# A change to a kernel

A Trainium2 kernel in Tile. Each change is traced through the code before it is run; then its result is given, and at the end why.

## The inputs

From the reference program:

~~~python
D_MODEL = 1024
BATCH = 1
SEQ = 512
DEPTH = 2
GRID_W = 64
CTX_LEN = 256
N_MIXERS = 2
N_CONV_LAYERS = (DEPTH + N_MIXERS - 1) // N_MIXERS
N_ATTN_LAYERS = DEPTH // N_MIXERS
HEAD_DIM = 128
N_HEADS = D_MODEL // HEAD_DIM
N_KV_HEADS = N_HEADS // 4
GQA_GROUP = N_HEADS // N_KV_HEADS
QKV_DIM = (N_HEADS + 2 * N_KV_HEADS) * HEAD_DIM
ROPE_THETA = 10000.0
ROPE_FREQS = HEAD_DIM // 4
Q_BLOCK = 128
D_FF = 2816
CONV_WIDTH = 3
N_SUBLAYERS = 3
N_MOD = 3
NORM_EPS = 1e-6
MACARON_WEIGHT = 0.5
kernel_name = "hybrid_conv_gqa_macaron_dit"
_drawn_inputs = setup_inputs
def setup_inputs(seed: int = 0) -> dict:
    key = jax.random.key(seed)
    ks = jax.random.split(key, 20)
    d, f = D_MODEL, D_FF
    nrm = jax.random.normal
    return {
        "x": nrm(ks[0], (BATCH, SEQ, d), jnp.float32),
        "c": nrm(ks[1], (BATCH, d), jnp.float32),
        "ctx": nrm(ks[2], (BATCH, CTX_LEN, d), jnp.float32),
        "c_ctx": nrm(ks[3], (d,), jnp.float32),
        "ada_w": nrm(ks[4], (DEPTH, d, N_SUBLAYERS * N_MOD * d), jnp.float32) * (0.5 * d ** -0.5),
        "ada_b": nrm(ks[5], (DEPTH, N_SUBLAYERS * N_MOD * d), jnp.float32) * 0.02,
        "norm_g": 1.0 + 0.02 * nrm(ks[6], (DEPTH, N_SUBLAYERS, d), jnp.float32),
        "final_g": 1.0 + 0.02 * nrm(ks[7], (d,), jnp.float32),
        "ffn_w_in": nrm(ks[8], (DEPTH, 2, d, 2 * f), jnp.float32) * d ** -0.5,
        "ffn_w_out": nrm(ks[9], (DEPTH, 2, f, d), jnp.float32) * f ** -0.5,
        "conv_w_in": nrm(ks[10], (N_CONV_LAYERS, d, 3 * d), jnp.float32) * d ** -0.5,
        "conv_w": nrm(ks[11], (N_CONV_LAYERS, CONV_WIDTH, d), jnp.float32) * CONV_WIDTH ** -0.5,
        "conv_w_out": nrm(ks[12], (N_CONV_LAYERS, d, d), jnp.float32) * d ** -0.5,
        "attn_w_qkv": nrm(ks[13], (N_ATTN_LAYERS, d, QKV_DIM), jnp.float32) * d ** -0.5,
        "attn_q_g": 1.0 + 0.02 * nrm(ks[14], (N_ATTN_LAYERS, HEAD_DIM), jnp.float32),
        "attn_k_g": 1.0 + 0.02 * nrm(ks[15], (N_ATTN_LAYERS, HEAD_DIM), jnp.float32),
        "attn_w_o": nrm(ks[16], (N_ATTN_LAYERS, N_HEADS * HEAD_DIM, d), jnp.float32) * (N_HEADS * HEAD_DIM) ** -0.5,
    }
def setup_inputs(seed=0):
    import zlib
    import numpy as np
    out = dict(_drawn_inputs(seed))
    spreads = {}
    factors = {'ctx': 5.278, 'norm_g': 4.064, 'final_g': 2.861, 'attn_q_g': 8.0, 'attn_k_g': 8.0}
    for name, (base, spread) in spreads.items():
        noise = np.random.default_rng([zlib.crc32(name.encode()), seed]).standard_normal(out[name].shape)
        drawn = base * np.exp(spread * noise) if base else spread * noise
        out[name] = __import__('jax').numpy.asarray(drawn.astype(out[name].dtype))
    for name, factor in factors.items():
        out[name] = (out[name] * factor).astype(out[name].dtype)
    return out
~~~

## The kernel

This version passes the check below. Parts that the changes do not touch are left out, as marked.

~~~python
import numpy as np
from contextlib import ExitStack, contextmanager
import concourse.bass as bass
import concourse.tile as tile
from concourse import mybir
from concourse._compat import with_exitstack
from concourse.masks import make_identity
F32 = mybir.dt.float32
F32R = mybir.dt.float32r
BF16 = mybir.dt.bfloat16
AF = mybir.ActivationFunctionType
ALU = mybir.AluOpType
AX = mybir.AxisListType
PSUM = bass.MemoryType.PSUM
P = 128
D = 1024
KC = D // P
F = 2816
FC = F // P
NL = 512
NX = 256
NT = NL + NX
HEADS = 8
KVH = 2
HD = 128
EPS = 1e-6
GRID_W = 64
ROPE_THETA = 10000.0
NF = HD // 4
FFN_PARTS = (5, 5, 4, 4, 4)
CONV_PARTS = (4, 4)
ATTN_PARTS = (4, 4)
LAT, CTX = 0, 1
BOTH = ((LAT, 0, NL), (CTX, NL, NX))
HALVES = ((LAT, 0, NL // 2), (LAT, NL // 2, NL // 2))
ORDERED = {mybir.EngineType.PE, mybir.EngineType.SP}
BOOT_ORDERED = {mybir.EngineType.DVE, mybir.EngineType.Activation}
LN_EXP = "natural_log_exp_and_others"
@with_exitstack
def backbone(ctx: ExitStack, tc: tile.TileContext, a: dict, out: bass.AP):
    nc = tc.nc
    act, dve, pe = nc.scalar, nc.vector, nc.tensor
    const = ctx.enter_context(tc.tile_pool(name="const", bufs=1))
    xp = ctx.enter_context(tc.tile_pool(name="xp", bufs=1))
    tmp = ctx.enter_context(tc.tile_pool(name="tmp", bufs=4))
    wp = ctx.enter_context(tc.tile_pool(name="wp", bufs=3))
    def ctile(name, shape, dt=F32):
        return const.tile(shape, dt, name=name, tag=name)
    def cload(name, shape, eng=nc.scalar):
        t = ctile("c_" + name, shape)
        eng.dma_start(t, a[name])
        return t
    bank = {}
    @contextmanager
    def psum(**tags):
        with ExitStack() as st:
            for tag, n in tags.items():
                pool = st.enter_context(tc.tile_pool(name=f"ps{tag}", bufs=n, space=PSUM))
                for t in tag:
                    bank[t] = pool, tag
            yield
    def ptile(name, shape=(P, 512)):
        pool, tag = bank[name]
        return pool.tile(list(shape), F32, name=f"ps_{name}", tag=tag)
    cvec = ctile("cvec", [P, KC, 2])
    nc.sync.dma_start(cvec, a["cvec"])
    ada_b = cload("ada_b", [P, 2, 9, KC])
    norm_g = cload("norm_g", [P, 2, 3, KC])
    fin_g = cload("final_g", [P, KC])
    conv_k = cload("conv_w", [P, 3, KC])
    q_g = cload("attn_q_g", [P, 2])
    k_g = cload("attn_k_g", [P, 2])
    ones_r = ctile("ones_r", [P, P], F32R)
    dve.memset(ones_r.bitcast(F32), 1.0)
    pick = ctile("pick", [P, 2 * HEADS], F32R)
    dve.memset(pick.bitcast(F32), 0.0)
    dve.memset(pick[:, HEADS : HEADS + 1].bitcast(F32), 1.0)
    ones_b = ctile("ones_b", [P, 1], BF16)
    dve.memset(ones_b, 1.0)
    eps_t = {}
    for dim in (D, HD):
        eps_t[dim] = ctile(f"eps{dim}", [P, 1])
        dve.memset(eps_t[dim], EPS * dim / P)
    ident = ctile("ident", [P, P])
    make_identity(nc, ident)
    mods = [ctile(f"mods{i}", [P, 9, KC, 2]) for i in range(2)]
    scl = ctile("scl", [P, KC, 2])
    gat = ctile("gat", [P, KC, 2])
    stream = []
    def out_items(w, k0, npart):
        per = 4 if 4 * npart <= 2 * KC else 2
        for m0 in range(0, KC, per):
            stream.append((w[:, m0 : m0 + per, k0 : k0 + npart, :], per, npart))
    def w_list():
        for i in range(2):
            for s in range(3):
# ... lines 97 to 109 left out
                else:
                    b = 2 * i + (s // 2)
                    f0 = 0
                    for npart in FFN_PARTS:
                        for f in range(f0, f0 + npart):
                            stream.append((a["ffn_w_in"][b, f], 2, KC))
                        out_items(a["ffn_w_out"][b], f0, npart)
                        f0 += npart
    w_list()
    prepped = []
    def w_prep(n):
        src, nu, kc = stream[n]
        raw = wp.tile([P, 2 * D], F32, name=f"raw{n}", tag="raw", bufs=2)
        raw = raw[:, : nu * kc * P].rearrange("p (u k c) -> p u k c", u=nu, c=P)
        nc.sync.dma_start(raw, src)
        units = []
        per = KC // kc
        for u0 in range(0, nu, per):
            w = min(per, nu - u0)
            th, tl = (wp.tile([P, D], F32R, name=f"w{z}{n}_{u0}", tag="w" + z, bufs=6) for z in "hl")
            th, tl = (t[:, : w * kc * P].rearrange("p (u k c) -> p u k c", u=w, c=P) for t in (th, tl))
            act.activation(th, raw[:, u0 : u0 + w], AF.Copy)
            dve.tensor_tensor(out=tl, in0=raw[:, u0 : u0 + w], in1=th.bitcast(F32), op=ALU.subtract)
            units += [(th[:, u], tl[:, u]) for u in range(w)]
        prepped.append(units)
    nused = [0]
    def w_ahead(k):
        while len(prepped) < min(nused[0] + k, len(stream)):
            w_prep(len(prepped))
    def w_get(ahead=2):
        w_ahead(ahead)
        units = prepped[nused[0]]
        prepped[nused[0]] = None
        nused[0] += 1
        return units
    def split(dsth, dstl, src):
        act.activation(dsth, src, AF.Copy)
        dve.tensor_tensor(out=dstl, in0=src, in1=dsth.bitcast(F32), op=ALU.subtract)
    silu_c = ctile("silu_c", [P, KC, 2])
    ada_tasks = []
    ada_done = set()
    def ada_setup():
        act.activation(silu_c, cvec, AF.Sigmoid)
        dve.tensor_mul(silu_c, silu_c, cvec)
    def ada_put(i, hm, src_ps, nv):
        ks = slice(4 * (hm % 2), 4 * (hm % 2) + 4)
        for v in range(nv):
            dve.tensor_tensor(out=mods[i][:, hm // 2, ks, v], in0=src_ps[:, :, v], in1=ada_b[:, i, hm // 2, ks], op=ALU.add)
        ada_done.add((i, hm))
    boot_slots = [0]
    def ada_direct(gp, i, hm):
        ps = ptile("B")
        loaded = []
        for k in range(KC):
            n = boot_slots[0] % 10
            boot_slots[0] += 1
            w = gp.tile([P, 512], F32, name=f"adw{hm}_{k}", tag=f"g{'hl'[n % 2]}{n // 2}")
            nc.sync.dma_start(w, a["ada_w"][i, hm, :, k, :])
            loaded.append(w)
        for k, w in enumerate(loaded):
            pe.matmul(ps[:2, :], silu_c[:, k, :], w, start=(k == 0), stop=(k == KC - 1))
            yield
        row = tmp.tile([P, NL], F32, name=f"adr{hm}", tag="t")
        dve.tensor_copy(row[:2, :512], ps[:2, :])
        pt = ptile("S", (P, 4, 2))
        for j in range(4):
            pe.transpose(pt[:, j, :], row[:2, j * P : (j + 1) * P], ident[:2, :2])
        ada_put(i, hm, pt, 2)
    def ada_task(i, hm, nv):
        st = {}
        def step(q):
            def run():
                if q == 0:
                    st["acc"] = apool.tile([P, 2, 512], F32, name=f"acc{i}_{hm}", tag="acc")
                acc = st["acc"]
                w = apool.tile([P, 2, 512], F32, name=f"aw{i}_{hm}_{q}", tag="aw", bufs=2)
                nc.scalar.dma_start(w, a["ada_w"][i, hm, :, 2 * q : 2 * q + 2, :])
                for k in range(2):
                    for v in range(nv):
                        sc = silu_c[:, 2 * q + k, v : v + 1]
                        if q == 0 and k == 0:
                            dve.tensor_scalar_mul(acc[:, v, :], w[:, k, :], sc)
                        else:
                            dve.scalar_tensor_tensor(out=acc[:, v, :], in0=w[:, k, :], scalar=sc, in1=acc[:, v, :], op0=ALU.mult, op1=ALU.add)
            return run
        def cut(v):
            acc = st["acc"][:, v, :]
            st["pieces"] = []
            for n in range(3):
                pc = apool.tile([P, 512], BF16, name=f"pc{i}_{hm}_{v}_{n}", tag=f"pc{n}")
                st["pieces"].append(pc)
                act.activation(pc, acc, AF.Copy)
                if n < 2:
                    dve.tensor_tensor(out=acc, in0=acc, in1=pc, op=ALU.subtract)
        def fin(v):
            if v == 0:
                st["pt"] = ptile("S", (P, 4, 2))
            for j in range(4):
                for n, pc in enumerate(st["pieces"]):
                    pe.matmul(st["pt"][:, j, v : v + 1], pc[:, j * P : (j + 1) * P], ones_b, start=(n == 0), stop=(n == 2))
        steps = [(False, step(q)) for q in range(3)]
        steps.append((False, lambda: (step(3)(), cut(0))))
        if nv == 1:
            steps.append((True, lambda: (fin(0), ada_put(i, hm, st["pt"], 1))))
        else:
            steps.append((True, lambda: (fin(0), cut(1))))
            steps.append((True, lambda: (fin(1), ada_put(i, hm, st["pt"], 2))))
        return steps
    def bg(n=1):
        for q in range(n):
            if ada_tasks and not (q and ada_tasks[0][0]):
                ada_tasks.pop(0)[1]()
    def mod_groups(i, m):
        return 1 if (i == 1 and m >= 5) else 2
    def ada_need(i, m):
        while not {(i, 2 * m), (i, 2 * m + 1)} <= ada_done:
            ada_tasks.pop(0)[1]()
    x_lat = xp.tile([P, KC, NL], F32, name="xl", tag="xl")
    xl = [x_lat[:, m, :] for m in range(KC)]
    ssq = xp.tile([P, NT], F32, name="ssq", tag="ssq")
    xc = [xp.tile([P, NX], F32, name=f"xc{m}", tag=f"xc{m}") for m in range(KC)]
    hh, hl = [None] * KC, [None] * KC
    def xs(m, off, n):
        return xl[m][:, off : off + n] if off < NL else xc[m]
    def sq_add(m, off, n):
        sl = ssq[:, off : off + n]
        if m == 0:
            act.activation(sl, xs(m, off, n), AF.Square)
        else:
            t = tmp.tile([P, NL], F32, name="sq", tag="t")
            act.activation(t[:, :n], xs(m, off, n), AF.Square)
            dve.tensor_add(sl, sl, t[:, :n])
    def preload_ln_exp():
        tc.keep_in_program_order(act.preload_act_table_set(LN_EXP))
    def rsqrt(r, ps, rows, n, dim):
        y = tmp.tile([P, NL], F32, name="y", tag="t")[:rows, :n]
        act.activation(y, ps, AF.Ln, scale=1.0 / dim)
        act.activation(y, y, AF.Exp, scale=-0.5)
        dve.tensor_mul(r, y, y)
        dve.scalar_tensor_tensor(out=r, in0=ps, scalar=-0.5 / dim, in1=r, op0=ALU.mult, op1=ALU.mult)
        dve.scalar_tensor_tensor(out=r, in0=r, scalar=1.5, in1=y, op0=ALU.add, op1=ALU.mult)
    def parts_of(src, n, dim):
        th = tmp.tile([P, NL], F32R, name="th", tag="th", bufs=1)[:, :n]
        tl = tmp.tile([P, NL], F32R, name="tl", tag="tl", bufs=1)[:, :n]
        act.activation(th, src, AF.Identity, bias=eps_t[dim])
        dve.scalar_tensor_tensor(out=tl, in0=src, scalar=eps_t[dim], in1=th.bitcast(F32), op0=ALU.add, op1=ALU.subtract)
        return th, tl
    def rstd_of(th, tl, n, dim, r):
        ps = ptile("S")[:, :n]
        pe.matmul(ps, ones_r, th, start=True, stop=False)
        pe.matmul(ps, ones_r, tl, start=False, stop=True)
        rsqrt(r, ps, P, n, dim)
    def scale_vec(i, s, ks=slice(0, KC)):
        for v in range(mod_groups(i, 3 * s + 1)):
            dve.scalar_tensor_tensor(out=scl[:, ks, v], in0=mods[i][:, 3 * s + 1, ks, v], scalar=1.0, in1=norm_g[:, i, s, ks], op0=ALU.add, op1=ALU.mult)
    def gate_vec(i, s, half):
        ada_need(i, 3 * s + 2)
        nv = mod_groups(i, 3 * s + 2)
        dve.tensor_scalar_mul(gat[:, :, :nv], mods[i][:, 3 * s + 2, :, :nv], 0.5 if half else 1.0)
    def norm_parts(grp):
        v, off, n = grp
        return parts_of(ssq[:, off : off + n], n, D)
    def norm_rstd(grp, th, tl):
        v, off, n = grp
        r = tmp.tile([P, NL], F32, name="r", tag="r", bufs=2)[:, :n]
        rstd_of(th, tl, n, D, r)
        return r
    def norm_mod(i, s, grp, r, ks=range(KC)):
        v, off, n = grp
        def low(m, t, hs):
            dve.scalar_tensor_tensor(out=hl[m][:, off : off + n], in0=t, scalar=mods[i][:, 3 * s, m, v : v + 1], in1=hs.bitcast(F32), op0=ALU.add, op1=ALU.subtract)
        late = None
        for m in ks:
            if off == 0:
                if m % 2 == 0:
                    pair = xp.tile([P, 2, NT], F32R, name=f"h{m // 2}", tag=f"h{m // 2}")
                    hh[m], hh[m + 1] = pair[:, 0, :], pair[:, 1, :]
                hl[m] = xp.tile([P, NT], F32R, name=f"hl{m}", tag=f"hl{m}")
            t = tmp.tile([P, NL], F32, name="t", tag="t")[:, :n]
            hs = hh[m][:, off : off + n]
            dve.scalar_tensor_tensor(out=t, in0=xs(m, off, n), scalar=scl[:, m, v : v + 1], in1=r, op0=ALU.mult, op1=ALU.mult)
            act.activation(hs, t, AF.Identity, bias=mods[i][:, 3 * s, m, v : v + 1])
            if late:
                low(*late)
            late = m, t, hs
        low(*late)
    def mm3(ps, wh, wl, xh, xl, first, last):
        pe.matmul(ps, wh, xh, start=first, stop=False)
        pe.matmul(ps, wh, xl, start=False, stop=False)
        pe.matmul(ps, wl, xh, start=False, stop=last)
    def banks(grp, count, own=False):
        v, off, n = grp
        got = []
        tag = "A" if off == 0 else "B"
        if n == 512 or own:
            return [ptile(tag) for _ in range(count)]
        for c in range(0, count, 2):
            t = ptile(tag, (P, 2, 256))
            got += [t[:, 0, :], t[:, 1, :]][: count - c]
        return got
    def project(grp, units, ps, interleave=False, mid=None, hooks={}):
        v, off, n = grp
        up = list(zip(units, ps))
        order = [(k, q) for k in range(KC) for q in up] if interleave else [(k, q) for q in up for k in range(KC)]
        for q, (k, ((wh, wl), p)) in enumerate(order):
            hook = hooks.get(q, mid if 2 * q == len(order) else None)
            if hook:
                hook()
            mm3(p[:, :n], wh[:, k, :], wl[:, k, :], hh[k][:, off : off + n], hl[k][:, off : off + n], k == 0, k == KC - 1)
    pending = []
    results = []
    def settle():
        if pending:
            pending.pop(0)()
    def out_steps(groups, gh, gl, npart, after):
        def run(grp, m0, units):
            v, off, n = grp
            ps = banks(grp, 2)
            for (wh, wl), p in zip(units, ps):
                for f in range(npart):
                    mm3(p[:, :n], wh[:, f, :], wl[:, f, :], gh[f][:, off : off + n], gl[f][:, off : off + n], f == 0, f == npart - 1)
            for u, p in enumerate(ps):
                x = xs(m0 + u, off, n)
                dve.scalar_tensor_tensor(out=x, in0=p[:, :n], scalar=gat[:, m0 + u, v : v + 1], in1=x, op0=ALU.mult, op1=ALU.add)
        held = []
        m0 = 0
        while m0 < KC:
            units = w_get()
            for u0 in range(0, len(units), 2):
                run(groups[0], m0 + u0, units[u0 : u0 + 2])
                if after:
                    held.append((m0 + u0, units[u0 : u0 + 2]))
                    sq_add(m0 + u0, *groups[0][1:])
                    sq_add(m0 + u0 + 1, *groups[0][1:])
# ... lines 344 to 361 left out
            def squares():
                if after is not final:
                    for m in range(KC):
                        sq_add(m, *groups[1][1:])
                pending.append(lambda parts=norm_parts(groups[1]): after(groups[1], parts))
            pending.append(squares)
    def out_phase(*args):
        for _ in out_steps(*args):
            pass
    def gated(gp, count, name):
        return ([gp.tile([P, NT], F32R, name=f"{name}{z}{f}", tag=f"g{z}{f}") for f in range(count)] for z in "hl")
    def ffn(gp, i, s, groups, after, boot=None):
        gh, gl = gated(gp, max(FFN_PARTS), "g")
        def tail(grp, f, ps, pinned=False):
            v, off, n = grp
            t = tmp.tile([P, NL], F32, name="sg", tag="t")[:, :n]
            sig = act.activation(t, ps[0][:, :n], AF.Sigmoid)
            if pinned:
                tc.keep_in_program_order(sig)
            dve.tensor_mul(t, t, ps[0][:, :n])
            dve.tensor_mul(t, t, ps[1][:, :n])
            split(gh[f][:, off : off + n], gl[f][:, off : off + n], t)
        for pi, npart in enumerate(FFN_PARTS):
            f = 0
            while f < npart:
                cnt = 2 if (pi == 0 and f == 0) else 1
                units = [w_get(1 if boot else 2) for _ in range(cnt)]
                rate = 2 if (i, s, pi) == (0, 0, 0) else 1
                for grp in groups:
                    if boot:
                        ps = [banks(grp, 4)]
                        ps = [ps[0][:2], ps[0][2:]]
                        project(grp, units[0] + units[1], ps[0] + ps[1], interleave=True, hooks=boot)
                        boot = None
                    elif cnt == 2:
                        ps = [banks(grp, 2, own=True) for c in range(cnt)] if grp is groups[0] else []
                        for c in range(cnt):
                            if grp is not groups[0]:
                                ps.append(banks(grp, 2))
                            project(grp, units[c], ps[c], interleave=(c == 0 and grp is groups[0]), mid=settle if c else None)
                            if rate == 2:
                                bg()
                            if grp is groups[0]:
                                settle() if c == 0 else None
                            else:
                                tail(grp, f + c, ps[c])
                    else:
                        ps = [banks(grp, 2)]
                        project(grp, units[0][:1], ps[0][:1])
                        if grp is groups[0]:
                            bg(rate)
                        project(grp, units[0][1:], ps[0][1:])
                        bg(rate)
                        tail(grp, f, ps[0])
                    if cnt == 2 and grp is groups[0]:
                        for c in range(cnt):
                            tail(grp, f + c, ps[c], pinned=True)
                f += cnt
            if pi == 0:
                gate_vec(i, s, True)
            out_phase(groups, gh, gl, npart, after if pi == len(FFN_PARTS) - 1 else None)
    def conv(gp, i, s, groups, after):
        gh, gl = gated(gp, max(CONV_PARTS), "z")
        def head(grp, ps):
            v, off, n = grp
            u = gp.tile([P, NL + 2], F32, name="u", tag="u", bufs=2)
            dve.memset(u[:, 0:1], 0.0)
            dve.memset(u[:, n + 1 : n + 2], 0.0)
            t = tmp.tile([P, NL], F32, name="cv", tag="t")[:, :n]
            act.activation(t, ps[0][:, :n], AF.Copy)
            dve.tensor_mul(u[:, 1 : n + 1], t, ps[1][:, :n])
            return u
        def tail(grp, j, jj, u, p):
            v, off, n = grp
            y = tmp.tile([P, NL], F32, name="cy", tag="t")[:, :n]
            dve.tensor_scalar_mul(y, u[:, 0:n], conv_k[:, 0, j : j + 1])
            dve.scalar_tensor_tensor(out=y, in0=u[:, 1 : n + 1], scalar=conv_k[:, 1, j : j + 1], in1=y, op0=ALU.mult, op1=ALU.add)
            dve.scalar_tensor_tensor(out=y, in0=u[:, 2 : n + 2], scalar=conv_k[:, 2, j : j + 1], in1=y, op0=ALU.mult, op1=ALU.add)
            dve.tensor_mul(y, y, p[:, :n])
            split(gh[jj][:, off : off + n], gl[jj][:, off : off + n], y)
        j = 0
        for pi, npart in enumerate(CONV_PARTS):
            for jj in range(npart):
                first = pi == 0 and jj == 0
                cv = w_get()
                bb = w_get()
                us = {}
                for grp in groups:
                    ps = banks(grp, 2, own=first)
                    project(grp, cv, ps, interleave=first)
                    settle()
                    us[grp] = head(grp, ps)
                    bg(2)
                    ps = banks(grp, 1)
                    project(grp, bb, ps, mid=settle)
                    tail(grp, j, jj, us[grp], ps[0])
                j += 1
            if pi == 0:
                gate_vec(i, s, False)
            out_phase(groups, gh, gl, npart, after if pi == 1 else None)
    def attention(gp, i, s, after):
        isq = HD ** -0.5
        kh, kl = ([gp.tile([P, NT], F32R, name=f"k{z}{g}", tag=f"k{z}{g}") for g in range(KVH)] for z in "hl")
        vh, vl = ([gp.tile([P, 6, HD], F32R, name=f"v{z}{g}", tag=f"v{z}{g}") for g in range(KVH)] for z in "hl")
        qf = [gp.tile([P, NL], F32, name=f"qf{h}", tag=f"qf{h}") for h in range(HEADS)]
        rq = gp.tile([P, 4, HEADS], F32, name="rq", tag="rq")
        nrq = gp.tile([P, 4, HEADS], F32, name="nrq", tag="nrq")
        with tc.tile_pool(name="rope", bufs=1) as rp, psum(A=4, B=2, S=1, Q=1):
            rope_c = rp.tile([P, NL], F32, name="rope_c", tag="rope_c")
            nc.sync.dma_start(rope_c, a["rope_c"])
            rope_s = rp.tile([P, NL], F32, name="rope_s", tag="rope_s")
            nc.sync.dma_start(rope_s, a["rope_s"])
            pq = ptile("Q", (HEADS, NL))
            def turned(dst, p, g, n):
                w = tmp.tile([P, NL], F32, name="hw", tag="t")[:, :n]
                for b in range(4):
                    act.activation(w[32 * b : 32 * b + 32], p[32 * (b ^ 1) : 32 * (b ^ 1) + 32], AF.Copy)
                dve.scalar_tensor_tensor(out=dst, in0=p, scalar=g[:, 0:1], in1=rope_c, op0=ALU.mult, op1=ALU.mult)
                dve.scalar_tensor_tensor(out=w, in0=w, scalar=g[:, 1:2], in1=rope_s, op0=ALU.mult, op1=ALU.mult)
                dve.tensor_add(dst, dst, w)
            def k_head(p, u, grp):
                v, off, n = grp
                t = tmp.tile([P, NL], F32, name="hs", tag="t")[:, :n]
                act.activation(t, p, AF.Square)
                parts = parts_of(t, n, HD)
                q = tmp.tile([P, NL], F32, name="hq", tag="r", bufs=2)[:, :n]
# ... lines 488 to 491 left out
                def post():
                    r = tmp.tile([P, NL], F32, name="hr", tag="t")[:, :n]
                    rstd_of(*parts, n, HD, r)
                    dve.tensor_mul(q, q, r)
                    split(kh[u][:, off : off + n], kl[u][:, off : off + n], q)
                return post
            def q_head(p, h):
                t = tmp.tile([P, NL], F32, name="hs", tag="t")
                act.activation(t, p, AF.Square)
                th, tl = parts_of(t, NL, HD)
                turned(qf[h], p, q_g, NL)
                def post():
                    pe.matmul(pq, pick[:, HEADS - h : 2 * HEADS - h], th, start=(h == 0), stop=False)
                    pe.matmul(pq, pick[:, HEADS - h : 2 * HEADS - h], tl, start=False, stop=(h == HEADS - 1))
                return post
            lat, cxt = BOTH
            heads = []
            def next_head():
                return heads.pop(0)() if heads else None
            def q_project(h, mid):
                ps = banks(lat, 1)
                project(lat, wq[h % 2 : h % 2 + 1], ps, mid=mid)
                heads.append(lambda: q_head(ps[0], h))
            def k_project(grp, mid):
                ps = banks(grp, 2, own=(grp is lat))
                project(grp, wk, ps, interleave=(grp is lat), mid=mid)
                heads.extend(lambda u=u: k_head(ps[u][:, : grp[2]], u, grp) for u in range(KVH))
# ... lines 519 to 530 left out
            for sc in range(6):
                post = next_head()
                p = ptile("B", (P, 2, 256))[:, 0, :]
# ... lines 534 to 545 left out
                if sc == 3:
                    r8 = tmp.tile([P, NL], F32, name="r8", tag="r", bufs=2)[:HEADS, :]
                    rsqrt(r8, pq, HEADS, NL, HD)
            pt = ptile("S", (P, 4, HEADS))
# ... lines 550 to 553 left out
        def o_tiles(g):
            if g == 0:
                ts = [xp.tile([P, NT], F32R, name=f"oa{f}", tag=f"hl{f}") for f in range(8)]
            else:
                ts = [gp.tile([P, NL], F32R, name=f"ob{f}", tag=f"qf{f}") for f in range(4)]
                ts += [gp.tile([P, NT], F32R, name=f"oc{t}", tag=t) for t in ("kh0", "kl0", "vh0", "vl0")]
            return [t[:, :NL] for t in ts[:4]], [t[:, :NL] for t in ts[4:]]
        with tc.tile_pool(name="core", bufs=2) as cp, psum(C=2, O=1), ExitStack() as more:
            more.enter_context(psum(T=3))
            gate_vec(i, s, False)
            st = {}
            def scores(h, blk):
                g = h // 4
                if blk == 0:
                    qh = tmp.tile([P, NL], F32R, name="qh", tag="r", bufs=2)
                    ql = tmp.tile([P, NL], F32R, name="ql", tag=("th", "tl")[h % 2], bufs=1)
                    split(qh, ql, qf[h])
                    st[h] = qh, ql
                qh, ql = st[h]
                qs = slice(blk * P, (blk + 1) * P)
                sc = ptile("C", (P, 1024))[:, :NT]
                for off, n in ((0, NL), (NL, NX)):
                    p = sc[:, off : off + n]
                    pe.matmul(p, qh[:, qs], kh[g][:, off : off + n], start=True, stop=False)
                    pe.matmul(p, qh[:, qs], kl[g][:, off : off + n], start=False, stop=False)
                    pe.matmul(p, ql[:, qs], kh[g][:, off : off + n], start=False, stop=True)
                sm = tmp.tile([P, 4], F32, name="sm", tag="st", bufs=4)
                dve.reduce_max(sm[:, 0:1], sc, axis=AX.X)
                dve.tensor_mul(sm[:, 1:2], sm[:, 0:1], nrq[:, blk, h : h + 1])
                pr = cp.tile([P, NT], F32, name="pr", tag="pr")
                act.activation(pr, sc, AF.Exp, bias=sm[:, 1:2], scale=rq[:, blk, h : h + 1], accum_out=sm[:, 2:3])
                dve.reciprocal(sm[:, 3:4], sm[:, 2:3])
                if blk % 2:
                    act.activation(pr, pr, AF.Copy, scale=sm[:, 3:4])
                else:
                    dve.tensor_scalar_mul(pr, pr, sm[:, 3:4])
                return pr
            def turn(h, blk, pr):
                half, qq = divmod(blk, 2)
                if qq == 0:
                    st["p"] = [xp.tile([P, 6, 2 * P], F32R, name=f"p{z}", tag=f"h{2 * half + z}") for z in range(2)]
                ph, pl = st["p"]
                for c0 in (0, 3):
                    pt = ptile("T", (P, 4, P))[:, :3, :]
                    for c in range(3):
                        pe.transpose(pt[:, c, :], pr[:, (c0 + c) * P : (c0 + c + 1) * P], ident)
                    at = slice(c0, c0 + 3), slice(qq * P, (qq + 1) * P)
                    split(ph[:, *at], pl[:, *at], pt)
                return ph, pl
            def values(h, half, ph, pl):
                g = h // 4
                if half == 0:
                    st["po"] = ptile("O", (P, 2, 2 * P))
                    if h % 4 == 0:
                        st["o"] = o_tiles(g)
                p = st["po"][:, half, :]
                for c in range(6):
                    mm3(p, vh[g][:, c, :], vl[g][:, c, :], ph[:, c, :], pl[:, c, :], c == 0, c == 5)
                hs = slice(half * 2 * P, (half + 1) * 2 * P)
                oh, ol = st["o"]
                split(oh[h % 4][:, hs], ol[h % 4][:, hs], p)
# ... lines 615 to 638 left out
        with psum(A=4, B=3, S=1):
            out_phase(HALVES, oh, ol, 4, after)
    def final(grp, parts):
        v, off, n = grp
        r = norm_rstd(grp, *parts)
        def scaled():
            for m in range(KC):
                x = xs(m, off, n)
                dve.scalar_tensor_tensor(out=x, in0=x, scalar=fin_g[:, m : m + 1], in1=r, op0=ALU.mult, op1=ALU.mult)
                if m % 2:
                    pair = out[m - 1 : m + 1, :, off : off + n].rearrange("m p n -> p m n")
                    nc.sync.dma_start(pair, x_lat[:, m - 1 : m + 1, off : off + n])
        results.append(scaled)
    for i in range(2):
        for hm in range(18):
            if i or hm > 3:
                ada_tasks.extend(ada_task(i, hm, mod_groups(i, hm // 2)))
    def then(i, s):
        def go(grp, parts):
            if grp[1] == 0:
                ada_need(i, 3 * s)
                ada_need(i, 3 * s + 1)
                scale_vec(i, s)
            norm_mod(i, s, grp, norm_rstd(grp, *parts))
        return go
    with tc.tile_pool(name="apool", bufs=1) as apool, tc.tile_pool(name="g0", bufs=1) as gp, psum(A=4, B=3, S=1):
        lat, cxt = BOTH
        boot_order = ctx.enter_context(ExitStack())
        boot_order.enter_context(tc.manual_schedule(engines=BOOT_ORDERED))
        ada_setup()
        scale, shift = ada_direct(gp, 0, 2), ada_direct(gp, 0, 0)
        for _ in range(KC):
            next(scale)
        for m in range(KC):
            nc.sync.dma_start(xl[m], a["x"][m, :, :NL])
        preload_ln_exp()
        for m in range(KC):
            sq_add(m, 0, NL)
            if m == 3:
                next(scale, None)
        parts = norm_parts(lat)
        for _ in range(4):
            next(shift)
        r = norm_rstd(lat, *parts)
        for _ in shift:
            pass
        w_ahead(1)
        scale_vec(0, 0, slice(0, 4))
        norm_mod(0, 0, lat, r, range(4))
        w_ahead(2)
        def rest():
            for hm in (3, 1):
                yield from ada_direct(gp, 0, hm)
            scale_vec(0, 0, slice(4, 8))
            norm_mod(0, 0, lat, r, range(4, 8))
            for m in range(KC):
                nc.sync.dma_start(xc[m], a["x"][m, :, NL:])
            for m in range(KC):
                sq_add(m, NL, NX)
            boot_order.close()
            pending.append(lambda p=norm_parts(cxt): norm_mod(0, 0, cxt, norm_rstd(cxt, *p)))
            yield
        rest = rest()
        boot = {q: lambda: next(rest, None) for q in range(17)}
        boot[28] = settle
        ffn(gp, 0, 0, BOTH, then(0, 1), boot)
        conv(gp, 0, 1, BOTH, then(0, 2))
        ffn(gp, 0, 2, BOTH, then(1, 0))
        ffn(gp, 1, 0, BOTH, then(1, 1))
        bg(len(ada_tasks))
    with tc.tile_pool(name="g1", bufs=1) as gp:
        attention(gp, 1, 1, then(1, 2))
    with tc.tile_pool(name="g2", bufs=1) as gp, psum(A=4, B=3, S=1):
        ffn(gp, 1, 2, HALVES, final)
        settle()
        settle()
        for scaled in results:
            scaled()
def _rope_tables():
    t = np.arange(NL)
    row = (t // GRID_W).astype(np.float32)
    col = (t % GRID_W).astype(np.float32)
    inv = (np.float32(ROPE_THETA) ** (-np.arange(NF, dtype=np.float32) / np.float32(NF))).astype(np.float32)
    c = np.empty((P, NL), np.float32)
    s = np.empty((P, NL), np.float32)
    for ax, pos in enumerate((row, col)):
        ang = inv[:, None] * pos[None, :]
        for half in range(2):
            sl = slice(64 * ax + 32 * half, 64 * ax + 32 * half + 32)
            c[sl] = np.cos(ang)
            s[sl] = np.sin(ang) if half else -np.sin(ang)
    return c, s
def _layout(i):
    def arr(name):
        return np.asarray(i[name])
    def vec(v):
        return v.reshape(*v.shape[:-1], KC, P)
    o = {}
# ... lines 737 to 748 left out
    o["conv_w_out"] = arr("conv_w_out")[0].reshape(KC, P, KC, P).transpose(1, 2, 0, 3)
    w = arr("attn_w_qkv")[0].reshape(KC, P, 6, 2, P)
    qk = w.transpose(2, 1, 3, 0, 4)
    v = w[:, :, 5].transpose(1, 0, 2, 3).reshape(1, P, 2, KC, P)
    o["attn_w_qkv"] = np.concatenate([qk[4:5], qk[0:4], v], axis=0)
    for n in ("attn_q_g", "attn_k_g"):
        g = arr(n)[0].reshape(2, 2, NF)
        o[n] = np.stack([g.reshape(P), g[:, ::-1].reshape(P)], axis=1)
    o["attn_w_o"] = arr("attn_w_o")[0].reshape(KC, P, KC, P).transpose(1, 2, 0, 3)
    o["rope_c"], o["rope_s"] = _rope_tables()
    return {k: np.ascontiguousarray(v, dtype=np.float32) for k, v in o.items()}
def kernel(**inputs):
    import concourse.bacc as _bacc
    import concourse.tile as _tile
    from concourse.bass_utils import run_bass_kernel_spmd as _run
    nc = _bacc.Bacc("TRN2", target_bir_lowering=False, num_devices=1)
    arrays, args = {}, {}
    for name, v in _layout(inputs).items():
        arrays[f"in_{name}"] = v
        args[name] = nc.dram_tensor(f"in_{name}", v.shape, F32, kind="ExternalInput").ap()
    out = nc.dram_tensor("out_0", (KC, P, NL), F32, kind="ExternalOutput").ap()
    with _tile.TileContext(nc) as tc, tc.manual_schedule(engines=ORDERED):
        backbone(tc, args, out)
    r = _run(nc, [arrays], core_ids=[0])
    got = r.results[0]["out_0"]
    return np.ascontiguousarray(got.reshape(D, NL).T)[None]
~~~

## The check

Each version is built for the chip and then run in the instruction-level simulator with its race detector on. The run must end, and the outputs must be finite and agree with the reference within bounds. A version can fail by a data race, a semaphore race, a deadlock, NaN or inf, wrong values, a read of memory that it has not written, or a refusal by the build. The simulator fills memory that was never written with NaN and refuses most reads of bytes that still belong to an earlier tile. Tile gives a tile its slot at its first write; tiles of one tag take their slots in the order in which the code first writes them, while other ready work may be reordered; a deadlock over slots is found when the kernel is built.

## Change 1, to the kernel above

~~~diff
--- before.py
+++ after.py
@@ -35,6 +35,8 @@
 HALVES = ((LAT, 0, NL // 2), (LAT, NL // 2, NL // 2))
 ORDERED = {mybir.EngineType.PE, mybir.EngineType.SP}
 BOOT_ORDERED = {mybir.EngineType.DVE, mybir.EngineType.Activation}
+EARLY = ((0, 4), (0, 5))
+VECTORS = (("cvec", 2 * KC), ("ada_b", 18 * KC), ("norm_g", 6 * KC), ("final_g", KC), ("conv_w", 3 * KC), ("attn_q_g", 2), ("attn_k_g", 2))
 LN_EXP = "natural_log_exp_and_others"
 @with_exitstack
 def backbone(ctx: ExitStack, tc: tile.TileContext, a: dict, out: bass.AP):
@@ -46,10 +48,6 @@
     wp = ctx.enter_context(tc.tile_pool(name="wp", bufs=3))
     def ctile(name, shape, dt=F32):
         return const.tile(shape, dt, name=name, tag=name)
-    def cload(name, shape, eng=nc.scalar):
-        t = ctile("c_" + name, shape)
-        eng.dma_start(t, a[name])
-        return t
     bank = {}
     @contextmanager
     def psum(**tags):
@@ -62,19 +60,25 @@
     def ptile(name, shape=(P, 512)):
         pool, tag = bank[name]
         return pool.tile(list(shape), F32, name=f"ps_{name}", tag=tag)
-    cvec = ctile("cvec", [P, KC, 2])
-    nc.sync.dma_start(cvec, a["cvec"])
-    ada_b = cload("ada_b", [P, 2, 9, KC])
-    norm_g = cload("norm_g", [P, 2, 3, KC])
-    fin_g = cload("final_g", [P, KC])
-    conv_k = cload("conv_w", [P, 3, KC])
-    q_g = cload("attn_q_g", [P, 2])
-    k_g = cload("attn_k_g", [P, 2])
+    packed = ctile("packed", [P, sum(n for _, n in VECTORS)])
+    nc.sync.dma_start(packed, a["vectors"])
+    vec, at = {}, 0
+    for name, n in VECTORS:
+        vec[name] = packed[:, at : at + n]
+        at += n
+    cvec = vec["cvec"].rearrange("p (k v) -> p k v", v=2)
+    ada_b = vec["ada_b"].rearrange("p (i m k) -> p i m k", i=2, k=KC)
+    norm_g = vec["norm_g"].rearrange("p (i s k) -> p i s k", i=2, k=KC)
+    fin_g = vec["final_g"]
+    conv_k = vec["conv_w"].rearrange("p (w k) -> p w k", k=KC)
+    q_g, k_g = vec["attn_q_g"], vec["attn_k_g"]
     ones_r = ctile("ones_r", [P, P], F32R)
     dve.memset(ones_r.bitcast(F32), 1.0)
     pick = ctile("pick", [P, 2 * HEADS], F32R)
     dve.memset(pick.bitcast(F32), 0.0)
     dve.memset(pick[:, HEADS : HEADS + 1].bitcast(F32), 1.0)
+    ones_f = ctile("ones_f", [P, 1])
+    dve.memset(ones_f, 1.0)
     ones_b = ctile("ones_b", [P, 1], BF16)
     dve.memset(ones_b, 1.0)
     eps_t = {}
@@ -122,16 +126,19 @@
         raw = wp.tile([P, 2 * D], F32, name=f"raw{n}", tag="raw", bufs=2)
         raw = raw[:, : nu * kc * P].rearrange("p (u k c) -> p u k c", u=nu, c=P)
         nc.sync.dma_start(raw, src)
-        units = []
+        units, todo = [], []
+        cuts = [slice(0, 4), slice(4, 8)] if n == 0 else [slice(0, kc)]
         per = KC // kc
         for u0 in range(0, nu, per):
             w = min(per, nu - u0)
             th, tl = (wp.tile([P, D], F32R, name=f"w{z}{n}_{u0}", tag="w" + z, bufs=6) for z in "hl")
             th, tl = (t[:, : w * kc * P].rearrange("p (u k c) -> p u k c", u=w, c=P) for t in (th, tl))
-            act.activation(th, raw[:, u0 : u0 + w], AF.Copy)
-            dve.tensor_tensor(out=tl, in0=raw[:, u0 : u0 + w], in1=th.bitcast(F32), op=ALU.subtract)
             units += [(th[:, u], tl[:, u]) for u in range(w)]
+            todo += [(th[:, :, ks], tl[:, :, ks], raw[:, u0 : u0 + w, ks]) for ks in cuts]
         prepped.append(units)
+        for t in todo[:: len(cuts)]:
+            split(*t)
+        return [t for n, t in enumerate(todo) if n % len(cuts)]
     nused = [0]
     def w_ahead(k):
         while len(prepped) < min(nused[0] + k, len(stream)):
@@ -151,14 +158,13 @@
     def ada_setup():
         act.activation(silu_c, cvec, AF.Sigmoid)
         dve.tensor_mul(silu_c, silu_c, cvec)
-    def ada_put(i, hm, src_ps, nv):
+    def ada_put(i, hm, src_ps, vs):
         ks = slice(4 * (hm % 2), 4 * (hm % 2) + 4)
-        for v in range(nv):
+        for v in vs:
             dve.tensor_tensor(out=mods[i][:, hm // 2, ks, v], in0=src_ps[:, :, v], in1=ada_b[:, i, hm // 2, ks], op=ALU.add)
         ada_done.add((i, hm))
     boot_slots = [0]
-    def ada_direct(gp, i, hm):
-        ps = ptile("B")
+    def ada_load(gp, i, hm):
         loaded = []
         for k in range(KC):
             n = boot_slots[0] % 10
@@ -166,15 +172,34 @@
             w = gp.tile([P, 512], F32, name=f"adw{hm}_{k}", tag=f"g{'hl'[n % 2]}{n // 2}")
             nc.sync.dma_start(w, a["ada_w"][i, hm, :, k, :])
             loaded.append(w)
+        return loaded
+    def ada_direct(i, hm, loaded):
+        ps = ptile("B")
         for k, w in enumerate(loaded):
             pe.matmul(ps[:2, :], silu_c[:, k, :], w, start=(k == 0), stop=(k == KC - 1))
             yield
         row = tmp.tile([P, NL], F32, name=f"adr{hm}", tag="t")
-        dve.tensor_copy(row[:2, :512], ps[:2, :])
+        act.activation(row[:2, :512], ps[:2, :], AF.Copy)
         pt = ptile("S", (P, 4, 2))
         for j in range(4):
             pe.transpose(pt[:, j, :], row[:2, j * P : (j + 1) * P], ident[:2, :2])
-        ada_put(i, hm, pt, 2)
+        ada_put(i, hm, pt, range(2))
+    def ada_add(acc, w, k, v, first):
+        if first:
+            dve.tensor_scalar_mul(acc, w, silu_c[:, k, v : v + 1])
+        else:
+            dve.scalar_tensor_tensor(out=acc, in0=w, scalar=silu_c[:, k, v : v + 1], in1=acc, op0=ALU.mult, op1=ALU.add)
+    def ada_split(i, hm, loaded):
+        acc = apool.tile([P, 2, 512], F32, name=f"acc{i}_{hm}", tag="acc")
+        for v in range(2):
+            for k, w in enumerate(loaded):
+                ada_add(acc[:, v, :], w, k, v, k == 0)
+                yield
+            pt = ptile("S", (P, 4, 2))
+            for j in range(4):
+                pe.matmul(pt[:, j, v : v + 1], acc[:, v, j * P : (j + 1) * P], ones_f, start=True, stop=True)
+            ada_put(i, hm, pt, [v])
+            yield
     def ada_task(i, hm, nv):
         st = {}
         def step(q):
@@ -183,14 +208,10 @@
                     st["acc"] = apool.tile([P, 2, 512], F32, name=f"acc{i}_{hm}", tag="acc")
                 acc = st["acc"]
                 w = apool.tile([P, 2, 512], F32, name=f"aw{i}_{hm}_{q}", tag="aw", bufs=2)
-                nc.scalar.dma_start(w, a["ada_w"][i, hm, :, 2 * q : 2 * q + 2, :])
+                (nc.sync if (i, hm) in EARLY else nc.scalar).dma_start(w, a["ada_w"][i, hm, :, 2 * q : 2 * q + 2, :])
                 for k in range(2):
                     for v in range(nv):
-                        sc = silu_c[:, 2 * q + k, v : v + 1]
-                        if q == 0 and k == 0:
-                            dve.tensor_scalar_mul(acc[:, v, :], w[:, k, :], sc)
-                        else:
-                            dve.scalar_tensor_tensor(out=acc[:, v, :], in0=w[:, k, :], scalar=sc, in1=acc[:, v, :], op0=ALU.mult, op1=ALU.add)
+                        ada_add(acc[:, v, :], w[:, k, :], 2 * q + k, v, q == 0 and k == 0)
             return run
         def cut(v):
             acc = st["acc"][:, v, :]
@@ -210,10 +231,10 @@
         steps = [(False, step(q)) for q in range(3)]
         steps.append((False, lambda: (step(3)(), cut(0))))
         if nv == 1:
-            steps.append((True, lambda: (fin(0), ada_put(i, hm, st["pt"], 1))))
+            steps.append((True, lambda: (fin(0), ada_put(i, hm, st["pt"], range(1)))))
         else:
             steps.append((True, lambda: (fin(0), cut(1))))
-            steps.append((True, lambda: (fin(1), ada_put(i, hm, st["pt"], 2))))
+            steps.append((True, lambda: (fin(1), ada_put(i, hm, st["pt"], range(2)))))
         return steps
     def bg(n=1):
         for q in range(n):
@@ -274,7 +295,12 @@
         r = tmp.tile([P, NL], F32, name="r", tag="r", bufs=2)[:, :n]
         rstd_of(th, tl, n, D, r)
         return r
-    def norm_mod(i, s, grp, r, ks=range(KC)):
+    def scaled(grp, r, m):
+        v, off, n = grp
+        t = tmp.tile([P, NL], F32, name="t", tag="t")[:, :n]
+        dve.scalar_tensor_tensor(out=t, in0=xs(m, off, n), scalar=scl[:, m, v : v + 1], in1=r, op0=ALU.mult, op1=ALU.mult)
+        return t
+    def norm_mod(i, s, grp, r, ks=range(KC), ts={}):
         v, off, n = grp
         def low(m, t, hs):
             dve.scalar_tensor_tensor(out=hl[m][:, off : off + n], in0=t, scalar=mods[i][:, 3 * s, m, v : v + 1], in1=hs.bitcast(F32), op0=ALU.add, op1=ALU.subtract)
@@ -285,9 +311,10 @@
                     pair = xp.tile([P, 2, NT], F32R, name=f"h{m // 2}", tag=f"h{m // 2}")
                     hh[m], hh[m + 1] = pair[:, 0, :], pair[:, 1, :]
                 hl[m] = xp.tile([P, NT], F32R, name=f"hl{m}", tag=f"hl{m}")
-            t = tmp.tile([P, NL], F32, name="t", tag="t")[:, :n]
+            t = ts.get(m)
+            if t is None:
+                t = scaled(grp, r, m)
             hs = hh[m][:, off : off + n]
-            dve.scalar_tensor_tensor(out=t, in0=xs(m, off, n), scalar=scl[:, m, v : v + 1], in1=r, op0=ALU.mult, op1=ALU.mult)
             act.activation(hs, t, AF.Identity, bias=mods[i][:, 3 * s, m, v : v + 1])
             if late:
                 low(*late)
@@ -310,7 +337,7 @@
     def project(grp, units, ps, interleave=False, mid=None, hooks={}):
         v, off, n = grp
         up = list(zip(units, ps))
-        order = [(k, q) for k in range(KC) for q in up] if interleave else [(k, q) for q in up for k in range(KC)]
+        order = interleave(up) if callable(interleave) else [(k, q) for k in range(KC) for q in up] if interleave else [(k, q) for q in up for k in range(KC)]
         for q, (k, ((wh, wl), p)) in enumerate(order):
             hook = hooks.get(q, mid if 2 * q == len(order) else None)
             if hook:
@@ -318,6 +345,7 @@
             mm3(p[:, :n], wh[:, k, :], wl[:, k, :], hh[k][:, off : off + n], hl[k][:, off : off + n], k == 0, k == KC - 1)
     pending = []
     results = []
+    gates = []
     def settle():
         if pending:
             pending.pop(0)()
@@ -328,6 +356,8 @@
             for (wh, wl), p in zip(units, ps):
                 for f in range(npart):
                     mm3(p[:, :n], wh[:, f, :], wl[:, f, :], gh[f][:, off : off + n], gl[f][:, off : off + n], f == 0, f == npart - 1)
+            if gates:
+                gates.pop()()
             for u, p in enumerate(ps):
                 x = xs(m0 + u, off, n)
                 dve.scalar_tensor_tensor(out=x, in0=p[:, :n], scalar=gat[:, m0 + u, v : v + 1], in1=x, op0=ALU.mult, op1=ALU.add)
@@ -381,19 +411,34 @@
             dve.tensor_mul(t, t, ps[0][:, :n])
             dve.tensor_mul(t, t, ps[1][:, :n])
             split(gh[f][:, off : off + n], gl[f][:, off : off + n], t)
+        def first(lat, cxt):
+            units = [w_get(1), w_get(1)]
+            ps = [banks(lat, 2), banks(lat, 2)]
+            halves = lambda up: [(k, q) for ks, us in ((0, (0, 2)), (0, (2, 4)), (4, (0, 4))) for k in range(ks, ks + 4) for q in up[slice(*us)]]
+            project(lat, units[0] + units[1], ps[0] + ps[1], interleave=halves, hooks={q: boot for q in range(11)})
+            units.append(w_get(1))
+            boot()
+            ps.append([ptile("B"), ptile("B")])
+            project(lat, units[2], ps[2], hooks={4: boot, 10: boot})
+            for c in (2, 0, 1):
+                tail(lat, c, ps[c])
+            boot()
+            for c in range(3):
+                ps = banks(cxt, 2)
+                project(cxt, units[c], ps)
+                bg()
+                tail(cxt, c, ps)
         for pi, npart in enumerate(FFN_PARTS):
             f = 0
+            if boot and pi == 0:
+                first(*groups)
+                f = 3
             while f < npart:
                 cnt = 2 if (pi == 0 and f == 0) else 1
-                units = [w_get(1 if boot else 2) for _ in range(cnt)]
+                units = [w_get() for _ in range(cnt)]
                 rate = 2 if (i, s, pi) == (0, 0, 0) else 1
                 for grp in groups:
-                    if boot:
-                        ps = [banks(grp, 4)]
-                        ps = [ps[0][:2], ps[0][2:]]
-                        project(grp, units[0] + units[1], ps[0] + ps[1], interleave=True, hooks=boot)
-                        boot = None
-                    elif cnt == 2:
+                    if cnt == 2:
                         ps = [banks(grp, 2, own=True) for c in range(cnt)] if grp is groups[0] else []
                         for c in range(cnt):
                             if grp is not groups[0]:
@@ -418,7 +463,7 @@
                             tail(grp, f + c, ps[c], pinned=True)
                 f += cnt
             if pi == 0:
-                gate_vec(i, s, True)
+                gates.append(lambda: gate_vec(i, s, True))
             out_phase(groups, gh, gl, npart, after if pi == len(FFN_PARTS) - 1 else None)
     def conv(gp, i, s, groups, after):
         gh, gl = gated(gp, max(CONV_PARTS), "z")
@@ -457,7 +502,7 @@
                     tail(grp, j, jj, us[grp], ps[0])
                 j += 1
             if pi == 0:
-                gate_vec(i, s, False)
+                gates.append(lambda: gate_vec(i, s, False))
             out_phase(groups, gh, gl, npart, after if pi == 1 else None)
     def attention(gp, i, s, after):
         isq = HD ** -0.5
@@ -560,7 +605,7 @@
             return [t[:, :NL] for t in ts[:4]], [t[:, :NL] for t in ts[4:]]
         with tc.tile_pool(name="core", bufs=2) as cp, psum(C=2, O=1), ExitStack() as more:
             more.enter_context(psum(T=3))
-            gate_vec(i, s, False)
+            gates.append(lambda: gate_vec(i, s, False))
             st = {}
             def scores(h, blk):
                 g = h // 4
@@ -666,41 +711,63 @@
         boot_order = ctx.enter_context(ExitStack())
         boot_order.enter_context(tc.manual_schedule(engines=BOOT_ORDERED))
         ada_setup()
-        scale, shift = ada_direct(gp, 0, 2), ada_direct(gp, 0, 0)
+        scale = ada_direct(0, 2, ada_load(gp, 0, 2))
         for _ in range(KC):
             next(scale)
         for m in range(KC):
             nc.sync.dma_start(xl[m], a["x"][m, :, :NL])
         preload_ln_exp()
+        shift = ada_direct(0, 0, ada_load(gp, 0, 0))
+        for _ in range(3):
+            next(shift)
         for m in range(KC):
             sq_add(m, 0, NL)
-            if m == 3:
-                next(scale, None)
         parts = norm_parts(lat)
-        for _ in range(4):
+        r = norm_rstd(lat, *parts)
+        for _ in range(3):
             next(shift)
-        r = norm_rstd(lat, *parts)
-        for _ in shift:
-            pass
-        w_ahead(1)
+        next(scale, None)
+        for _ in range(2):
+            next(shift)
         scale_vec(0, 0, slice(0, 4))
-        norm_mod(0, 0, lat, r, range(4))
-        w_ahead(2)
-        def rest():
-            for hm in (3, 1):
-                yield from ada_direct(gp, 0, hm)
-            scale_vec(0, 0, slice(4, 8))
-            norm_mod(0, 0, lat, r, range(4, 8))
+        ts = {m: scaled(lat, r, m) for m in range(2)}
+        next(shift, None)
+        rest = w_prep(0)
+        norm_mod(0, 0, lat, r, range(2), ts)
+        for t in rest:
+            split(*t)
+        norm_mod(0, 0, lat, r, range(2, 4))
+        def boot_steps():
+            scale = ada_direct(0, 3, ada_load(gp, 0, 3))
+            shift = ada_load(gp, 0, 1)
             for m in range(KC):
                 nc.sync.dma_start(xc[m], a["x"][m, :, NL:])
+            for _ in range(KC):
+                next(scale)
+                yield
+            shift = ada_split(0, 1, shift)
+            for _ in range(KC):
+                next(shift)
+            next(scale, None)
+            scale_vec(0, 0, slice(4, 8))
+            for _ in range(2):
+                yield
+            next(shift)
+            norm_mod(0, 0, lat, r, range(4, 8))
+            yield
             for m in range(KC):
                 sq_add(m, NL, NX)
+                next(shift)
+            parts = norm_parts(cxt)
+            yield
+            rx = norm_rstd(cxt, *parts)
+            yield
+            next(shift)
+            norm_mod(0, 0, cxt, rx)
+            yield
             boot_order.close()
-            pending.append(lambda p=norm_parts(cxt): norm_mod(0, 0, cxt, norm_rstd(cxt, *p)))
-            yield
-        rest = rest()
-        boot = {q: lambda: next(rest, None) for q in range(17)}
-        boot[28] = settle
+        steps = boot_steps()
+        boot = lambda: next(steps, None)
         ffn(gp, 0, 0, BOTH, then(0, 1), boot)
         conv(gp, 0, 1, BOTH, then(0, 2))
         ffn(gp, 0, 2, BOTH, then(1, 0))
@@ -756,6 +823,7 @@
         o[n] = np.stack([g.reshape(P), g[:, ::-1].reshape(P)], axis=1)
     o["attn_w_o"] = arr("attn_w_o")[0].reshape(KC, P, KC, P).transpose(1, 2, 0, 3)
     o["rope_c"], o["rope_s"] = _rope_tables()
+    o["vectors"] = np.concatenate([o.pop(n).reshape(P, -1) for n, _ in VECTORS], axis=1)
     return {k: np.ascontiguousarray(v, dtype=np.float32) for k, v in o.items()}
 def kernel(**inputs):
     import concourse.bacc as _bacc
~~~

### Trace

1. The hunks, in order.
- EARLY and VECTORS constants; `cload` removed; seven vector tiles become slices of `packed`; `ones_f` is new.
- `w_prep` splits in pieces through `split` and returns the rest (tags raw, wh, wl).
- `ada_put` takes a list of v; `ada_load` leaves `ada_direct`, whose row copy moves to ScalarE; `ada_add` and `ada_split` are new (tags acc, S).
- Tasks in EARLY load on SP.
- `scaled` leaves `norm_mod`; `project` takes a callable order; `gates` defers `gate_vec` into `run`.
- `first` in `ffn` replaces the boot branch (banks A, B; tags g*).
- The boot sequence becomes `boot_steps`; `_layout` packs `vectors`.

2. Packing. The widths are 16, 144, 48, 8, 24, 2 and 2, in all 244 columns. Each old DMA had a tile with P first, and `o.pop(n).reshape(P, -1)` flattens the trailing dims in that order. The rearranges give back (k v), (i m k), (i s k) and (w k). `_layout` is partly left out; the printed gains are stacked on axis 1, giving (P, 2), which fits. The pops run before the assignment, so `in_vectors` is made by the existing loop. `ones_f` is filled by memset before use.

3. `w_prep(0)`. nu=2, kc=8, per=1, so `todo` is u0 cut 0, u0 cut 1, u1 cut 0, u1 cut 1. `todo[::2]` splits k 0..3 of both units; the returned odd entries are k 4..7, split by `for t in rest: split(*t)`. Could a weight half stay unwritten? For n>0, one cut covers `slice(0, kc)` and the returned list is empty. Every half is written before `ffn` is entered.

4. Early boot order. `scale` (hm 2) runs 8 matmuls, then `shift` (hm 0) 3, then `norm_rstd`, 3 more, then `next(scale, None)` performs transposes and `ada_put`. Two more matmuls make 8 for `shift`. `scale_vec` for k 0..3 follows hm 2's put. `ts` reads scl 0 and 1 and r, all written. `next(shift, None)` then writes mods row 0, k 0..3, before `norm_mod` reads them as bias.
Tag t has 4 slots: y, row 2, ts0, ts1; row 0 and t for m=2 take those of y and row 2, free after `rsqrt` and hm 2's transposes, and m=3 takes row 0's, whose last readers, its transposes, came before hm 0's `ada_put`. No slot cycle forms. The single S bank goes rstd, hm 2, hm 0, each read before the next is written.

5. Counting boots in `first`. Hooks q=0..10 give 11 calls. Calls 1 to 8 each run one hm 3 matmul. Call 9 runs eight v=0 adds of hm 1, then `next(scale, None)` puts hm 3, then `scale_vec` for k 4..7. Call 10 does nothing. Call 11: `next(shift)` does the v=0 column sums and put, then `norm_mod` builds lat m 4..7.
Does the projection read hh[4] before that? `halves` yields 8 entries for units 0 and 1 at k 0..3, 8 for units 2 and 3, and only from q=16 k 4..7. Call 11 is at q=10, so the write comes first.
Call 12 (after the third `w_get`): eight context squares with eight v=1 adds, then parts. Call 13 (hook 4): `norm_rstd`. Call 14 (hook 10): v=1 sums and put, context `norm_mod`. Call 15 closes the boot order. The context projections come after call 15, so their hh and hl are written.

6. Slots g*. The counter mod 10 gives hm 2 slots 0..7; hm 0 8, 9, 0..5; hm 3 6..9, 0..3; hm 1 4..9, 0, 1. The hm 1 loads from k=2 wait on hm 3's matmuls k 0..5. SP is ordered: raw 0, raw 1, hm 3, hm 1, xc, raw 2. Can PE be stuck behind SP? The hm 3 matmuls interleave with mm3 entries q=0..6, needing unit 0 weights and hh 0..3 only, all from earlier loads. hm 3's loads wait on hm 2 and hm 0, finished earlier. So hm 1 proceeds, then xc and raw 2.
`tail(lat, 2, …)` writes gh2 and gl2, slots 4 and 5, held by hm 1 k 0 and 1. Their last readers are the v=1 adds in call 12, issued before the tails. gh0 and gl0 wait on hm 1 k 6 and 7, likewise; gh1 and gl1 on hm 3 k 6 and 7. With DVE and ScalarE still in program order, every release precedes the write that needs it.

7. Weight slots. Three stream entries use 6 wh and 6 wl tiles, exactly bufs=6. `w_get(1)` prefetches nothing more; entries 3 and 4 are prepared at f=3, after all context projections of 0..2. raw 2 reuses raw 0 after both halves have been split. No deadlock follows.

8. PSUM. lat uses four A banks for units 0 and 1, two B banks for unit 2. B has 3 slots: hm 2, hm 0, hm 3 went first, each read by its row copy by call 9. The context tiles take the third B, then those freed by the tails. A4+B3+S1 is 8 banks. `halves` interleaves groups only across separate banks. A context tile packs two groups in one bank, but the order finishes the first before the second's start clears bits; the Trainium skill's PSUM page says such a start clears bits and not data. The `ada_split` columns are likewise single closed matmuls, and `ada_put` reads only column v.
The ScalarE row copy reads PSUM and writes SBUF, which that engine may do.

9. Accumulator tile. `acc` of hm 1 is last read by call 14's matmuls; the first `bg()` comes after call 15, so task hm 4's acc follows it. Its SP loads have two aw slots, freed by adds of earlier steps. `ada_add` keeps the old operations and indices.

10. Gates. The lambda binds i and s as arguments. `run` pops it after its first matmuls and before `scalar=gat[...]`. Could two gates be queued, or a stale one be used? Each append is followed by an `out_phase`, or in attention by out steps partly left out; `run` is the printed reader of gat and pops first. `ada_need` inside may use S and PE, while `run` holds only A or B banks. By attention all tasks are drained by `bg(len(ada_tasks))`, so the closed apool is not touched.

11. Names. `for scaled in results` rebinds the outer `scaled`, but `settle` and every `norm_mod` are done by then. In `boot_steps`, `scale`, `shift` and `parts` are local, and `r` is the outer lat r; tag r has 2 slots, so rx takes the other. `ada_split(0, 1, shift)` evaluates its argument before rebinding.

12. Weighing. No unwritten read, slot cycle or wrong index was found. The riskiest new access is the tail's write to gh2 over an ada weight that is now read twice; the eight `next(shift)` calls in call 12 close it. The forecast is a pass, with residual doubt over the left-out lines.

Verdict before the run: it passes the check (chance of passing: 83 in 100).

### Result

The version passed the check.

## Why change 1 passed

A near version deadlocked:

~~~text
DeadlockException: Deadlock detected!
Tile u_5687 (needed by I-5688, InstMemset from kernel.py::447) is waiting for a slot of tag 'u' (without tag= or offset=, a tile's tag is its name) of pool 'g0' (bufs=2); all of that tag's slots are held by u_5427, u_5569.
Tile wh3_0_353 (needed by I-355, InstActivation from kernel.py::133) is waiting for a slot of tag 'wh' of pool 'wp' (bufs=6); all of that tag's slots are held by wh0_0_238, wh0_1_242, wh1_0_280, wh1_1_284, wh2_0_343, wh2_1_347.
Tile aw0_4_2_781 (needed by I-782, InstDMACopy from kernel.py::218) is waiting for a slot of tag 'aw' of pool 'apool' (bufs=2); all of that tag's slots are held by aw0_4_0_682, aw0_4_1_743.
[cut]
~~~

From that version to this one (the hunks that bear on the fault; 13 others are left out):

~~~diff
--- before.py
+++ after.py
@@ -401,17 +412,32 @@
             dve.tensor_mul(t, t, ps[1][:, :n])
             split(gh[f][:, off : off + n], gl[f][:, off : off + n], t)
+        def first(lat, cxt):
+            units = [w_get(1), w_get(1)]
+            ps = [banks(lat, 2), banks(lat, 2)]
+            halves = lambda up: [(k, q) for ks, us in ((0, (0, 2)), (0, (2, 4)), (4, (0, 4))) for k in range(ks, ks + 4) for q in up[slice(*us)]]
+            project(lat, units[0] + units[1], ps[0] + ps[1], interleave=halves, hooks={q: boot for q in range(11)})
+            units.append(w_get(1))
+            boot()
+            ps.append([ptile("B"), ptile("B")])
+            project(lat, units[2], ps[2], hooks={4: boot, 10: boot})
+            for c in (2, 0, 1):
+                tail(lat, c, ps[c])
+            boot()
+            for c in range(3):
+                ps = banks(cxt, 2)
+                project(cxt, units[c], ps)
+                bg()
+                tail(cxt, c, ps)
         for pi, npart in enumerate(FFN_PARTS):
             f = 0
+            if boot and pi == 0:
+                first(*groups)
+                f = 3
             while f < npart:
                 cnt = 2 if (pi == 0 and f == 0) else 1
-                units = [w_get(1 if boot else 2) for _ in range(cnt)]
+                units = [w_get() for _ in range(cnt)]
                 rate = 2 if (i, s, pi) == (0, 0, 0) else 1
                 for grp in groups:
-                    if boot:
-                        ps = [banks(grp, 4)]
-                        ps = [ps[0][:2], ps[0][2:]]
-                        project(grp, units[0] + units[1], ps[0] + ps[1], interleave=lambda up: [(k, q) for ks, us in (((0, 4), (0, 2)), ((0, 4), (2, 4)), ((4, 8), (0, 4))) for k in range(*ks) for q in up[slice(*us)]], hooks=boot)
-                        boot = None
-                    elif cnt == 2:
+                    if cnt == 2:
                         ps = [banks(grp, 2, own=True) for c in range(cnt)] if grp is groups[0] else []
                         for c in range(cnt):
@@ -693,44 +719,54 @@
         preload_ln_exp()
         shift = ada_direct(0, 0, ada_load(gp, 0, 0))
+        for _ in range(3):
+            next(shift)
         for m in range(KC):
             sq_add(m, 0, NL)
-            if m == 3:
-                next(scale, None)
         parts = norm_parts(lat)
-        for _ in range(4):
+        r = norm_rstd(lat, *parts)
+        for _ in range(3):
             next(shift)
-        r = norm_rstd(lat, *parts)
-        for _ in shift:
-            pass
+        next(scale, None)
+        for _ in range(2):
+            next(shift)
         scale_vec(0, 0, slice(0, 4))
-        w_ahead(1)
-        norm_mod(0, 0, lat, r, range(4))
-        def rest():
-            scale = ada_load(gp, 0, 3)
-            scale = ada_direct(0, 3, scale)
+        ts = {m: scaled(lat, r, m) for m in range(2)}
+        next(shift, None)
+        rest = w_prep(0)
+        norm_mod(0, 0, lat, r, range(2), ts)
+        for t in rest:
+            split(*t)
+        norm_mod(0, 0, lat, r, range(2, 4))
+        def boot_steps():
+            scale = ada_direct(0, 3, ada_load(gp, 0, 3))
+            shift = ada_load(gp, 0, 1)
+            for m in range(KC):
+                nc.sync.dma_start(xc[m], a["x"][m, :, NL:])
             for _ in range(KC):
                 next(scale)
                 yield
-            w_ahead(2)
-            shift = ada_load(gp, 0, 1)
-            for _ in scale:
-                pass
+            shift = ada_split(0, 1, shift)
+            for _ in range(KC):
+                next(shift)
+            next(scale, None)
             scale_vec(0, 0, slice(4, 8))
-            shift = ada_split(0, 1, shift)
-            for m in range(KC):
-                nc.sync.dma_start(xc[m], a["x"][m, :, NL:])
-            for _ in range(4):
+            for _ in range(2):
                 yield
             next(shift)
             norm_mod(0, 0, lat, r, range(4, 8))
+            yield
             for m in range(KC):
                 sq_add(m, NL, NX)
+                next(shift)
+            parts = norm_parts(cxt)
+            yield
+            rx = norm_rstd(cxt, *parts)
+            yield
             next(shift)
+            norm_mod(0, 0, cxt, rx)
+            yield
             boot_order.close()
-            pending.append(lambda p=norm_parts(cxt): norm_mod(0, 0, cxt, norm_rstd(cxt, *p)))
-            yield
-        rest = rest()
-        boot = {q: lambda: next(rest, None) for q in range(17)}
-        boot[28] = settle
+        steps = boot_steps()
+        boot = lambda: next(steps, None)
         ffn(gp, 0, 0, BOTH, then(0, 1), boot)
         conv(gp, 0, 1, BOTH, then(0, 2))
~~~

The place most exposed is the wh/wl ring: `bufs=6`, two tiles per tag for each of the first FFN-input entries, so three of them fill it. Tile's message and that count decide the case.

In the near version `w_ahead(2)` runs inside `rest`, after two `w_get(1)` calls have made `nused` 2, so it prepares entries 2 and 3. The message shows this: `wh3_0_353`, wanted by an InstActivation, finds all wh slots held by wh0, wh1 and wh2. That split precedes `norm_mod(0, 0, lat, r, range(4, 8))` on ScalarE, which `BOOT_ORDERED` keeps in program order. Entry 0 is released only by its projections, which need `hh[4]` onward and then the context `norm_mod`, both behind the blocked split. The u and aw waits are likely consequences.

In this version `units.append(w_get(1))` prepares only entry 2. Entries 3 and 4 come from `w_get()` at `f = 3`, after the three context projections and after `boot_order.close()`. `boot_steps` contains no `w_ahead`. The kernel before the change also avoided it: its `w_ahead(2)` ran with `nused` 0 and left only entries 0 and 1 prepared.

On a chip. No chip run of this version is shown, and a pass in the simulator leaves that open.

The trace in hindsight. Step 7 decided it: "exactly bufs=6" and `w_get(1)` prefetching nothing more is what the near version violates. The ada slots, hook calls and 244 columns of steps 2, 5 and 6 recount correctly.

Step 10 reaches a true end but credits the wrong line in "all tasks are drained by `bg(len(ada_tasks))`". After its first pop, `bg` skips whenever `ada_tasks[0][0]` is true, so a flagged step at the head stops the drain; that line alone would not empty a queue. It had nothing left to empty: 184 steps were queued, and the printed `bg` calls before it have room for at least 196 pops.

The pass settles the slot-cycle doubts of steps 4, 6 and 7 for the build. Step 2 touched left-out `_layout` lines and step 10 left-out attention lines; both said so.

To carry over. When a prefetch of ring-buffered weights moves into a program-ordered boot sequence, count the entries prepared against `bufs`, and check that the entry needing a reused slot does not precede, on that engine, the work that frees it.
